# A change to a kernel

A Trainium2 kernel in Tile. Each change is traced through the code before it is run; then its result is given, and at the end why.

## The inputs

From the reference program:

~~~python
D_MODEL = 2048
BATCH = 1
SEQ = 256
DEPTH = 1
MIX_WIDTH = D_MODEL
ATTN_WIDTH = MIX_WIDTH // 2
CONV_WIDTH = MIX_WIDTH - ATTN_WIDTH
HEAD_DIM = 128
N_HEADS = ATTN_WIDTH // HEAD_DIM
CONV_GROUP = 128
N_CONV_GROUPS = CONV_WIDTH // CONV_GROUP
CONV_K = 3
IN_WIDTH = 3 * ATTN_WIDTH + 3 * CONV_WIDTH
MOBA_BLOCK = 256
MOBA_TOPK = 3
Q_CHUNK = 32
D_FF = 5632
FFN_CONV_K = 3
EPS = 1e-6
NEG_INF = -1e30
kernel_name = "hybrid_moba_shortconv_convffn_block"
_drawn_inputs = setup_inputs
def setup_inputs(seed: int = 0) -> dict:
    key = jax.random.key(seed)
    ks = jax.random.split(key, 20)
    f32 = jnp.float32
    nrm = lambda k, shape, s: jax.random.normal(k, shape, f32) * s
    gain = lambda k, shape: 1.0 + 0.02 * jax.random.normal(k, shape, f32)
    return {
        "x": jax.random.normal(ks[0], (BATCH, SEQ, D_MODEL), f32),
        "c": jax.random.normal(ks[1], (BATCH, D_MODEL), f32),
        "w_ada": nrm(ks[2], (DEPTH, D_MODEL, 6 * D_MODEL), 0.5 * D_MODEL ** -0.5),
        "b_ada": nrm(ks[3], (DEPTH, 6 * D_MODEL), 0.02),
        "norm1_g": gain(ks[4], (DEPTH, D_MODEL)),
        "w_in": nrm(ks[5], (DEPTH, D_MODEL, IN_WIDTH), D_MODEL ** -0.5),
        "q_norm_g": gain(ks[6], (DEPTH, HEAD_DIM)),
        "k_norm_g": gain(ks[7], (DEPTH, HEAD_DIM)),
        "conv_w": nrm(ks[8], (DEPTH, CONV_K, CONV_WIDTH), CONV_K ** -0.5),
        "conv_b": nrm(ks[9], (DEPTH, CONV_WIDTH), 0.02),
        "attn_out_g": gain(ks[10], (DEPTH, ATTN_WIDTH)),
        "conv_out_g": gain(ks[11], (DEPTH, CONV_WIDTH)),
        "w_out": nrm(ks[12], (DEPTH, MIX_WIDTH, D_MODEL), MIX_WIDTH ** -0.5),
        "norm2_g": gain(ks[13], (DEPTH, D_MODEL)),
        "w_ffn_up": nrm(ks[14], (DEPTH, D_MODEL, 2 * D_FF), D_MODEL ** -0.5),
        "ffn_conv_w": nrm(ks[15], (DEPTH, FFN_CONV_K, 2 * D_FF), FFN_CONV_K ** -0.5),
        "ffn_conv_b": nrm(ks[16], (DEPTH, 2 * D_FF), 0.02),
        "w_ffn_down": nrm(ks[17], (DEPTH, D_FF, D_MODEL), D_FF ** -0.5),
    }
def setup_inputs(seed=0):
    import zlib
    import numpy as np
    out = dict(_drawn_inputs(seed))
    spreads = {}
    factors = {'norm1_g': 7.366,
     'q_norm_g': 8.0,
     'k_norm_g': 8.0,
     'conv_b': 8.0,
     'attn_out_g': 8.0,
     'conv_out_g': 8.0,
     'norm2_g': 8.0,
     'ffn_conv_b': 8.0}
    for name, (base, spread) in spreads.items():
        noise = np.random.default_rng([zlib.crc32(name.encode()), seed]).standard_normal(out[name].shape)
        drawn = base * np.exp(spread * noise) if base else spread * noise
        out[name] = __import__('jax').numpy.asarray(drawn.astype(out[name].dtype))
    for name, factor in factors.items():
        out[name] = (out[name] * factor).astype(out[name].dtype)
    return out
~~~

## The kernel

This version passes the check below.

~~~python
from contextlib import ExitStack
import concourse.bass as bass
import concourse.tile as tile
from concourse import mybir
from concourse.masks import make_identity
from concourse._compat import with_exitstack
F32 = mybir.dt.float32
F32R = mybir.dt.float32r
AF = mybir.ActivationFunctionType
ALU = mybir.AluOpType
AX = mybir.AxisListType
P = 128
D = 2048
S = 256
NK = D // P
ATT = 1024
HD = 128
NH = 8
DFF = 5632
EPS = 1e-6
SCALE = HD ** -0.5
NEG = -1e30
SH1, SC1, G1, SH2, SC2, G2 = range(6)
@with_exitstack
def tile_block(
    ctx: ExitStack,
    tc: tile.TileContext,
    x, c, w_ada, b_ada, norm1_g, w_in, q_norm_g, k_norm_g, conv_w, conv_b,
    attn_out_g, conv_out_g, w_out, norm2_g, w_up, fcw, fcb, w_down, out,
):
    nc = tc.nc
    mm = nc.tensor.matmul
    act = nc.scalar.activation
    V = nc.vector
    const = ctx.enter_context(tc.tile_pool(name="const", bufs=1))
    sb = ctx.enter_context(tc.tile_pool(name="sb", bufs=1))
    ps = ctx.enter_context(tc.tile_pool(name="ps", bufs=1, space=bass.MemoryType.PSUM))
    ctx.enter_context(tc.manual_schedule())
    def bank(name):
        return ps.tile([P, 512], F32, tag="b", bufs=8, name=name)
    def t2k(name, dt=F32):
        return sb.tile([P, 512], dt, tag="t2k", bufs=N_T2K, name=name)
    def t1k(name, dt=F32):
        return sb.tile([P, 256], dt, tag="t1k", bufs=N_T1K, name=name)
    def small(n, name):
        return sb.tile([P, n], F32, tag="small", bufs=16, name=name, padded_shape=[P, 32])
    N_T2K, N_T1K, N_RAW, N_HL = 52, 8, 4, 3
    def rows(name, srcs):
        n = sum(r for _, r in srcs)
        t = const.tile([n, P], F32, name=name)
        at = 0
        for src, r in srcs:
            nc.scalar.dma_start(t[at:at + r, :], src.rearrange("(r p) -> r p", p=P))
            at += r
        return t, n
    vc, _ = rows("vc", [(c[0], 16)])
    ident = const.tile([P, P], F32, name="ident")
    make_identity(nc, ident)
    ones = const.tile([P, P], F32, name="ones")
    nc.vector.memset(ones, 1.0)
    c32 = const.tile([P, P], F32, name="c32")
    nc.vector.memset(c32, 1.0 / 32.0)
    mask = const.tile([P, 384], F32, name="mask")
    nc.gpsimd.memset(mask, 0.0)
    for a in (0, 256):
        nc.gpsimd.affine_select(out=mask[:, a:a + 128], in_=mask[:, a:a + 128],
                                compare_op=ALU.is_ge, fill=NEG, base=0,
                                pattern=[[-1, 128]], channel_multiplier=1)
    def to_cols(v, n, name):
        p = bank("pv_" + name)
        nc.tensor.transpose(p[:, :n], v[:n, :], ident[:n, :n])
        t = const.tile([P, n], F32, name=name)
        V.tensor_copy(t, p[:, :n])
        return t
    def rsqrt_a(ss, n, scale):
        m, t = small(n, "rsm"), small(n, "rst")
        V.tensor_scalar(m, ss, scale, EPS, op0=ALU.mult, op1=ALU.add)
        act(t, m, AF.Sqrt)
        return m, t
    def rsqrt_b(r, m, t):
        V.reciprocal(out=r, in_=t)
        V.scalar_tensor_tensor(out=t, in0=r, scalar=-0.5, in1=r, op0=ALU.mult, op1=ALU.mult)
        V.tensor_tensor(out=t, in0=t, in1=m, op=ALU.mult)
        V.scalar_tensor_tensor(out=r, in0=t, scalar=1.5, in1=r, op0=ALU.add, op1=ALU.mult)
    def rsqrt(r, ss, n, scale):
        rsqrt_b(r, *rsqrt_a(ss, n, scale))
    pending, ready = [], []
    def want(issue):
        pending.append(issue)
    def load_next():
        if pending:
            t = sb.tile([P, 4, 512], F32, tag="raw", bufs=N_RAW, name="raw")
            pending.pop(0)(t)
            ready.append(t)
    def take():
        t = ready.pop(0)
        return t
    def w_load(w, k0, nk, cols):
        def issue(t):
            if len(cols) == 1:
                a, n = cols[0]
                nc.sync.dma_start(
                    t[:, :nk, :n], w[0, k0 * P:(k0 + nk) * P, a:a + n].rearrange("(k p) f -> p k f", p=P))
            else:
                at = 0
                for a, n in cols:
                    nc.sync.dma_start(
                        t[:, :nk, at:at + n],
                        w[0, k0 * P:(k0 + nk) * P, a:a + n].rearrange("(k p) f -> p k f", p=P))
                    at += n
        return issue
    splits, halfway = [], []
    def split_hi(nk):
        t = take()
        hi = sb.tile([P, 4, 512], F32R, tag="hi", bufs=N_HL, name="hi")
        act(hi[:, :nk], t[:, :nk], AF.Copy)
        halfway.append((t, hi, nk))
    def split_lo():
        t, hi, nk = halfway.pop(0)
        lo = sb.tile([P, 4, 512], F32R, tag="lo", bufs=N_HL, name="lo")
        V.tensor_tensor(out=lo[:, :nk], in0=t[:, :nk], in1=hi[:, :nk].bitcast(F32), op=ALU.subtract)
        splits.append((hi, lo))
        load_next()
    csil = const.tile([P, NK], F32, name="csil")
    crep = const.tile([P, NK, 32], F32, name="crep")
    A1 = const.tile([P, NK], F32, name="A1")
    B1 = const.tile([P, NK], F32, name="B1")
    A2 = const.tile([P, NK], F32, name="A2")
    B2 = const.tile([P, NK], F32, name="B2")
    class Ada:
        def __init__(self, part, c0, pe, n=512):
            self.part, self.c0, self.pe, self.n = part, c0, pe, n
            self.rows = 2048 // n
            self.tiles = NK // self.rows
            self.nch = n // P
            self.acc = None
        def want(self, r):
            a = self.part * D + self.c0 * P
            k0 = r * self.rows
            def issue(t):
                nc.sync.dma_start(self.view(t), w_ada[0, k0 * P:(k0 + self.rows) * P, a:a + self.n]
                                  .rearrange("(k p) f -> p k f", p=P))
            return issue
        def view(self, t):
            return t.rearrange("p a b -> p (a b)").rearrange("p (k f) -> p k f", f=self.n)
        def consume(self, r):
            t = self.view(take())
            if self.pe:
                if r == 0:
                    self.acc = bank(f"ada{self.part}_{self.c0}")[:, :self.n]
                for j in range(self.rows):
                    q = 32 * (j % 4)
                    mm(self.acc[q:q + 32, :], crep[:, self.rows * r + j, :], t[:, j, :],
                       start=(r == 0 and j < 4), stop=(r == self.tiles - 1 and j >= self.rows - 4),
                       tile_position=(0, q))
            else:
                if r == 0:
                    self.acc = t2k(f"ada{self.part}_{self.c0}")[:, :self.n]
                for j in range(self.rows):
                    i = self.rows * r + j
                    if i == 0:
                        V.tensor_scalar(self.acc, t[:, j, :], csil[:, i:i + 1], None, op0=ALU.mult)
                    else:
                        V.scalar_tensor_tensor(out=self.acc, in0=t[:, j, :], scalar=csil[:, i:i + 1],
                                               in1=self.acc, op0=ALU.mult, op1=ALU.add)
            load_next()
        def evac(self):
            if self.pe:
                ev = t2k(f"adae{self.part}_{self.c0}")[:, :self.n]
                act(ev, self.acc, AF.Copy)
                self.acc = ev
            if self.part in (G1, G2):
                self.bias = t2k(f"gb{self.part}_{self.c0}")
                a = self.part * D + self.c0 * P
                nc.sync.dma_start(self.bias, b_ada[0:1, a:a + self.n].to_broadcast([P, self.n]))
        def cols(self):
            m = self.nch
            p = bank(f"adac{self.part}_{self.c0}")
            for k in range(m):
                nc.tensor.transpose(p[:, k * P:(k + 1) * P], self.acc[:, k * P:(k + 1) * P], ident)
            z = small(4, "adaz")[:, :m]
            if self.pe:
                V.tensor_reduce(out=z, in_=p[:, :self.n].rearrange("p (k j r) -> p k j r", j=4, r=32)[:, :, :, 0],
                                axis=AX.X, op=ALU.add)
            else:
                for k in range(m):
                    act(self.acc[:, k * P:(k + 1) * P], p[:, k * P:(k + 1) * P], AF.Copy,
                        accum_out=z[:, k:k + 1])
            b = bcol[:, self.part * NK + self.c0:self.part * NK + self.c0 + m]
            s = slice(self.c0, self.c0 + m)
            if self.part in (SH1, SH2):
                V.tensor_tensor(out=(B1 if self.part == SH1 else B2)[:, s], in0=z, in1=b, op=ALU.add)
            else:
                A, g = (A1, g1n) if self.part == SC1 else (A2, g2n)
                V.scalar_tensor_tensor(out=z, in0=z, scalar=1.0, in1=b, op0=ALU.add, op1=ALU.add)
                V.tensor_tensor(out=A[:, s], in0=z, in1=g[:, s], op=ALU.mult)
        def spread(self):
            p = bank(f"adab{self.part}_{self.c0}")
            mm(p, c32 if self.pe else ones, self.acc, start=True, stop=True)
            V.tensor_tensor(out=self.bias, in0=p, in1=self.bias, op=ALU.add)
            gB[self.part, self.c0 // 4] = self.bias
    gB = {}
    slots, tasks, extra = [], {}, {}
    def at(i, f, *a):
        tasks.setdefault(i, []).append((f, a))
    hT = {}
    pacc = {}
    mainp = {}
    QK = ["q0", "k0", "v0", "q1", "k1", "v1"]
    CV = ["c0", "x0", "g0", "c1", "x1", "g1"]
    COL = {"q0": 0, "q1": 1, "k0": 2, "k1": 3, "v0": 4, "v1": 5, "g0": 6, "g1": 7, "c0": 8, "c1": 9,
           "x0": 10, "x1": 11}
    ORDER = QK + CV
    SLICES = [(0, 4), (4, 10), (10, 16)]
    def halves(v):
        return v[:, :256], v[:, 256:]
    def mm_tok(key, hi, lo, kts, nk, first, last, by_t=False):
        if first:
            mainp[key] = [bank(f"m{key}{t}") for t in range(2)]
        order = [(k, t) for t in range(2) for k in range(nk)] if by_t else [(k, t) for k in range(nk) for t in range(2)]
        for k, t in order:
            o = mainp[key][t]
            a, b = (v[:, t * P:(t + 1) * P] for v in kts[k])
            mm(o, a, hi[:, k], start=(first and k == 0), stop=False)
            mm(o, a, lo[:, k], start=False, stop=False)
            mm(o, b, hi[:, k], start=False, stop=(last and k == nk - 1))
    def evac_in(f, si):
        for t in range(2):
            p = mainp[f, si][t]
            if si == 0:
                pacc[f, t] = t2k(f"pa_{f}{t}")
                act(pacc[f, t], p, AF.Copy)
            else:
                V.tensor_tensor(out=pacc[f, t], in0=p, in1=pacc[f, t], op=ALU.add)
    in_last = {}
    for si, (ka, kb) in enumerate(SLICES):
        for f in ORDER:
            n = 4 if kb - ka == 4 else 3
            for k in range(ka, kb, n):
                first, last = k == ka, k + n == kb
                def go(hi, lo, f=f, si=si, k=k, n=n, first=first, last=last):
                    mm_tok((f, si), hi, lo, [halves(hT[k + j]) for j in range(n)], n, first, last)
                slots.append((w_load(w_in, k, n, [(COL[f] * 512, 512)]), n, go))
            at(len(slots), evac_in, f, si)
            if si == 2:
                in_last[f] = len(slots)
    N_IN = len(slots)
    mixT = {}
    x1, x1T = {}, {}
    ss2 = const.tile([P, 4, 2], F32, name="ss2")
    rAC = {}
    def load_x():
        for t in range(2):
            for f in range(4):
                x1[t, f] = t2k(f"x1_{t}{f}")
                nc.sync.dma_start(x1[t, f], x[0, t * P:(t + 1) * P, f * 512:(f + 1) * 512])
    def evac_a(f):
        for t in range(2):
            y = t2k(f"y{f}{t}")
            V.scalar_tensor_tensor(out=y, in0=mainp["A", f][t], scalar=rAC["A"][:, t:t + 1], in1=gB[G1, f],
                                   op0=ALU.mult, op1=ALU.mult)
            V.tensor_tensor(out=x1[t, f], in0=y, in1=x1[t, f], op=ALU.add)
    def evac_c(f):
        for t in range(2):
            y = t2k(f"z{f}{t}")
            V.scalar_tensor_tensor(out=y, in0=mainp["C", f][t], scalar=rAC["C"][:, t:t + 1], in1=gB[G1, f],
                                   op0=ALU.mult, op1=ALU.mult)
            V.tensor_tensor(out=x1[t, f], in0=y, in1=x1[t, f], op=ALU.add)
    def evac_out(f):
        ys = [t2k(f"y{f}{t}") for t in range(2)]
        for t in range(2):
            act(ys[t], mainp["A", f][t], AF.Copy, scale=rAC["A"][:, t:t + 1])
        for t in range(2):
            y = ys[t]
            V.scalar_tensor_tensor(out=y, in0=mainp["C", f][t], scalar=rAC["C"][:, t:t + 1], in1=y,
                                   op0=ALU.mult, op1=ALU.add)
            V.tensor_tensor(out=y, in0=y, in1=gB[G1, f], op=ALU.mult)
            V.tensor_tensor(out=x1[t, f], in0=y, in1=x1[t, f], op=ALU.add)
    def sq_out(f):
        for t in range(2):
            act(t2k("x1s"), x1[t, f], AF.Square, accum_out=ss2[:, f, t:t + 1])
    def tr_out(f):
        for h in range(2):
            p = bank(f"x1t{f}{h}")
            for k in range(2):
                for t in range(2):
                    nc.tensor.transpose(p[:, k * 256 + t * P:k * 256 + (t + 1) * P],
                                        x1[t, f][:, (2 * h + k) * P:(2 * h + k + 1) * P], ident)
            x1T[f * 2 + h] = t2k(f"x1T{f}{h}")
            act(x1T[f * 2 + h], p, AF.Copy)
    def ss_part():
        V.tensor_reduce(out=ss2[:, 3], in_=ss2[:, :3].rearrange("p f t -> p t f"), axis=AX.X, op=ALU.add)
        V.tensor_scalar(ss2[:, 3], ss2[:, 3], 1.0 / D, EPS, op0=ALU.mult, op1=ALU.add)
        act(small(2, "pre"), ss2[:, 3], AF.Sqrt)
    seq = [(g, part, k) for part, k0 in (("A", 0), ("C", 8)) for k in (k0, k0 + 4) for g in (0, 1)]
    seq += [(g, part, k) for g in (2, 3) for part, k0 in (("A", 0), ("C", 8)) for k in (k0, k0 + 4)]
    for n, (f, part, k) in enumerate(seq):
        def go(hi, lo, part=part, f=f, k=k, tf=n == len(seq) - 1):
            mm_tok((part, f), hi, lo, [halves(mixT[k + j]) for j in range(4)], 4, k % 8 == 0, k % 8 == 4, tf)
        slots.append((w_load(w_out, k, 4, [(f * 512, 512)]), 4, go))
        i = len(slots)
        if f < 3 and k == 12:
            at(i, evac_out, f)
            at(i + 1, sq_out, f)
            at(i + 2, tr_out, f)
        elif f == 3 and k == 4:
            at(i, evac_a, f)
            at(i, ss_part)
    N_OUT = len(slots)
    h2T, gT, zp = {}, {}, {}
    rB = const.tile([P, 256], F32, name="rB")
    def norm2():
        m, q, r = small(2, "n2m"), small(2, "n2q"), small(2, "n2r")
        for t in range(2):
            act(t2k("x1s"), x1[t, 3], AF.Square, accum_out=q[:, t:t + 1])
        V.scalar_tensor_tensor(out=m, in0=q, scalar=1.0 / D, in1=ss2[:, 3], op0=ALU.mult, op1=ALU.add)
        act(q, m, AF.Sqrt)
        rsqrt_b(r, m, q)
        d = t1k("n2d")
        for t in range(2):
            V.tensor_scalar(d[:, t * P:(t + 1) * P], ident, r[:, t:t + 1], None, op0=ALU.mult)
        p = bank("n2b")
        mm(p[:, :256], ones, d, start=True, stop=True)
        V.tensor_copy(rB, p[:, :256])
    def h2_chunks(ks):
        ts = {}
        for n in range(len(ks) + 1):
            if n < len(ks):
                k = ks[n]
                xt = x1T[k // 2][:, (k % 2) * 256:(k % 2) * 256 + 256]
                t = ts[k] = t1k("h2f")
                V.scalar_tensor_tensor(out=t, in0=xt, scalar=A2[:, k:k + 1], in1=rB, op0=ALU.mult, op1=ALU.mult)
                h2T[k] = t2k(f"h2_{k}", F32R)
                act(h2T[k][:, :256], t, AF.Identity, bias=B2[:, k:k + 1])
            if n:
                k = ks[n - 1]
                V.scalar_tensor_tensor(out=h2T[k][:, 256:], in0=ts[k], scalar=B2[:, k:k + 1],
                                       in1=h2T[k][:, :256].bitcast(F32), op0=ALU.add, op1=ALU.subtract)
    at(N_OUT, evac_c, 3)
    at(N_OUT, norm2)
    at(N_OUT, h2_chunks, range(8))
    at(N_OUT + 1, tr_out, 3)
    ub, uy = {}, {}
    def up_sum(grp):
        new = grp not in ub
        c = [t2k(f"ub{grp}") for _ in range(2)]
        for ft in range(4):
            act(c[ft // 2][:, (ft % 2) * 256:(ft % 2) * 256 + 256], zp[grp][ft][:, 256:], AF.Copy)
        for ft in range(4):
            d = c[ft // 2][:, (ft % 2) * 256:(ft % 2) * 256 + 256]
            V.tensor_tensor(out=d, in0=zp[grp][ft][:, :256], in1=d, op=ALU.add)
        if new:
            ub[grp] = c
        else:
            for a, b in zip(ub[grp], c):
                V.tensor_tensor(out=a, in0=a, in1=b, op=ALU.add)
        del zp[grp]
    def up_conv(grp):
        uy[grp] = [t2k(f"uy{grp}") for _ in range(2)]
        for w in range(2):
            for j in range(2):
                i = w * 44 + 2 * grp + j
                b, y = (v[w][:, j * 256:(j + 1) * 256] for v in (ub[grp], uy[grp]))
                act(y, b, AF.Identity, bias=fcols[3][:, i:i + 1], scale=fcols[2][:, i:i + 1])
        for w in range(2):
            for j in range(2):
                i = w * 44 + 2 * grp + j
                b, y = (v[w][:, j * 256:(j + 1) * 256] for v in (ub[grp], uy[grp]))
                V.scalar_tensor_tensor(out=y[:, 1:], in0=b[:, :255], scalar=fcols[1][:, i:i + 1], in1=y[:, 1:],
                                       op0=ALU.mult, op1=ALU.add)
                V.scalar_tensor_tensor(out=y[:, 2:], in0=b[:, :254], scalar=fcols[0][:, i:i + 1], in1=y[:, 2:],
                                       op0=ALU.mult, op1=ALU.add)
        del ub[grp]
        act(uy[grp][0], uy[grp][0], AF.Silu)
    def up_gate(grp):
        g, u = uy.pop(grp)
        V.tensor_tensor(out=g, in0=g, in1=u, op=ALU.mult)
        hi, lo = t2k(f"gh{grp}", F32R), t2k(f"gl{grp}", F32R)
        act(hi, g, AF.Copy)
        V.tensor_tensor(out=lo, in0=g, in1=hi.bitcast(F32), op=ALU.subtract)
        for j in range(2):
            gT[2 * grp + j] = (hi[:, j * 256:(j + 1) * 256], lo[:, j * 256:(j + 1) * 256])
    dacc = {}
    def evac_down(seg, f):
        for t in range(2):
            p = mainp["D", seg, f][t]
            if seg == 0:
                dacc[t, f] = t2k(f"da{t}{f}")
                act(dacc[t, f], p, AF.Copy)
            elif seg < len(SEGS) - 1:
                V.tensor_tensor(out=dacc[t, f], in0=p, in1=dacc[t, f], op=ALU.add)
            else:
                y = t2k(f"d{f}{t}")
                V.tensor_tensor(out=y, in0=p, in1=gB[G2, f], op=ALU.mult)
                V.tensor_tensor(out=y, in0=y, in1=x1[t, f], op=ALU.add)
                nc.sync.dma_start(out[0, t * P:(t + 1) * P, f * 512:(f + 1) * 512], y)
    def gate_down(f):
        for t in range(2):
            V.tensor_tensor(out=dacc[t, f], in0=dacc[t, f], in1=gB[G2, f], op=ALU.mult)
            V.tensor_tensor(out=x1[t, f], in0=dacc[t, f], in1=x1[t, f], op=ALU.add)
    SEGS = [(0, 8), (8, 13), (13, 18), (18, 22)]
    for seg, (ga, gb_) in enumerate(SEGS):
        for ks in ([(0, 8), (8, 16)] if seg == 0 else [(0, 16)]):
            if ks == (8, 16):
                UP_2 = len(slots)
            for grp in range(ga, gb_):
                for k in range(ks[0], ks[1], 4):
                    def go(hi, lo, grp=grp, k=k, ks=ks):
                        if k == ks[0]:
                            zp[grp] = [bank(f"z{grp}_{ft}") for ft in range(4)]
                        for j in range(4):
                            xt = h2T[k + j]
                            first, last = k + j == ks[0], k + j == ks[1] - 1
                            for ft in range(4):
                                o = zp[grp][ft]
                                wh, wl = hi[:, j, ft * P:(ft + 1) * P], lo[:, j, ft * P:(ft + 1) * P]
                                if last:
                                    mm(o[:, :256], wl, xt[:, :256], start=False, stop=False)
                                mm(o, wh, xt, start=first, stop=last)
                                if not last:
                                    mm(o[:, :256], wl, xt[:, :256], start=False, stop=False)
                    slots.append((w_load(w_up, k, 4, [(grp * 256, 256), (DFF + grp * 256, 256)]), 4, go))
                at(len(slots), up_sum, grp)
                if ks[1] == 16:
                    d = grp // 2 if seg == 0 else 0
                    at(len(slots) + 1 + d, up_conv, grp)
                    at(len(slots) + 2 + d, up_gate, grp)
        ka, kb = 2 * ga, 2 * gb_
        if seg == len(SEGS) - 1:
            for f in range(4):
                at(len(slots) - 8 + 2 * f, gate_down, f)
        if seg == 1:
            UP_3 = len(slots)
        cuts = {16: (4, 4, 4, 4), 10: (4, 3, 3), 8: (3, 3, 2)}[kb - ka]
        parts = []
        for f in range(0, 4, 2):
            k = ka
            for n in cuts:
                parts += [(f, k, n), (f + 1, k, n)]
                k += n
        for f, k, n in parts:
            def go(hi, lo, seg=seg, f=f, k=k, n=n, ka=ka, kb=kb):
                mm_tok(("D", seg, f), hi, lo, [gT[k + j] for j in range(n)], n, k == ka, k + n == kb)
            slots.append((w_load(w_down, k, n, [(f * 512, 512)]), n, go))
            if k + n == kb:
                at(len(slots), evac_down, seg, f)
    def over(a, b, groups):
        n, total = 0, sum(g.tiles for g in groups)
        for g in groups:
            for r in range(g.tiles):
                s = a + n * (b - a) // total
                extra.setdefault(s, []).append((g, r))
                n += 1
            at(s + 1, g.evac)
            at(s + 2, g.spread if g.part in (G1, G2) else g.cols)
            if g.part in (SH1, SH2):
                ks = range(g.c0, g.c0 + g.nch)
                if g.part == SH1:
                    at(s + 3, h_chunks, ks)
                elif g.c0 >= 8:
                    at(s + 3, h2_chunks, ks)
    ada_init = [Ada(SC1, 0, True), Ada(SH1, 0, True)]
    def h_chunks(ks):
        ts = {}
        for n in range(len(ks) + 1):
            if n < len(ks):
                k = ks[n]
                xt = xnT[k // 2][:, (k % 2) * 256:(k % 2) * 256 + 256]
                t = ts[k] = t1k("hf")
                V.tensor_scalar(t, xt, A1[:, k:k + 1], B1[:, k:k + 1], op0=ALU.mult, op1=ALU.add)
                hT[k] = t2k(f"h{k}", F32R)
                act(hT[k][:, :256], t, AF.Copy)
            if n:
                k = ks[n - 1]
                V.tensor_tensor(out=hT[k][:, 256:], in0=ts[k], in1=hT[k][:, :256].bitcast(F32), op=ALU.subtract)
    over(0, 10, [Ada(SC1, 4, True), Ada(SH1, 4, False), Ada(SC1, 8, True, 256), Ada(SH1, 8, False, 256)])
    over(10, 31, [Ada(SC1, 10, False, 256), Ada(SH1, 10, False, 256), Ada(SC1, 12, False), Ada(SH1, 12, False)])
    over(31, 60, [Ada(G1, 0, False), Ada(G1, 4, True), Ada(G1, 8, True), Ada(G1, 12, True),
                  Ada(SC2, 0, True), Ada(SH2, 0, True)])
    over(60, 73, [Ada(SC2, 4, False), Ada(SH2, 4, False), Ada(SC2, 8, True)])
    over(N_OUT - 2, UP_2 - 4, [Ada(SH2, 8, True), Ada(SC2, 12, True), Ada(SH2, 12, True)])
    over(UP_3, UP_3 + 32, [Ada(G2, 4 * i, False) for i in range(4)])
    ssq = const.tile([P, 32], F32, name="ssq")
    rqk = const.tile([P, 32], F32, name="rqk")
    ssA = const.tile([P, 2], F32, name="ssA")
    def col(which, t, h):
        return (h // 4) * 16 + (0 if which == "q" else 8) + t * 4 + h % 4
    def qk_stat(f):
        which, half = f[0], int(f[1])
        for t in range(2):
            y = t2k("sqj")
            for j in range(4):
                i = col(which, t, 4 * half + j)
                act(y[:, j * P:(j + 1) * P], pacc[f, t][:, j * P:(j + 1) * P], AF.Square,
                    accum_out=ssq[:, i:i + 1])
    def qk_rs(half):
        return ssq[:, 16 * half:16 * half + 16], rqk[:, 16 * half:16 * half + 16]
    rs = {}
    def qk_root(half):
        rs[half] = rsqrt_a(qk_rs(half)[0], 16, 1.0 / HD)
    def qk_norm(half):
        rsqrt_b(qk_rs(half)[1], *rs[half])
        for w in "qk":
            for t in range(2):
                i = col(w, t, 4 * half)
                p3 = pacc[f"{w}{half}", t].rearrange("p (h d) -> p h d", d=HD)
                V.tensor_tensor(out=p3, in0=p3, in1=rqk[:, i:i + 4].unsqueeze(2).to_broadcast([P, 4, HD]),
                                op=ALU.mult)
    att = {}
    def att_t(h):
        p = bank(f"at{h}")
        for i, w in enumerate("qk"):
            for t in range(2):
                nc.tensor.transpose(p[:, i * 256 + t * P:i * 256 + (t + 1) * P],
                                    pacc[f"{w}{h // 4}", t][:, (h % 4) * P:(h % 4 + 1) * P], ident)
        qT, kT = t1k("qT"), t1k("kT")
        act(qT, p[:, :256], AF.Copy, scale=gq)
        V.tensor_scalar(kT, p[:, 256:], gk, None, op0=ALU.mult)
        att[h] = [qT, kT]
    def att_s(h):
        qT, kT = att[h]
        p = bank(f"as{h}")
        mm(p[:, :128], qT[:, :128], kT[:, :128], start=True, stop=True)
        mm(p[:, 128:384], qT[:, 128:], kT, start=True, stop=True)
        s = t2k("s")[:, :384]
        V.tensor_tensor(out=s, in0=p[:, :384], in1=mask, op=ALU.add)
        m, z = small(2, "m"), small(2, "z")
        V.reduce_max(out=m[:, 0:1], in_=s[:, :128], axis=AX.X)
        V.reduce_max(out=m[:, 1:2], in_=s[:, 128:], axis=AX.X)
        V.tensor_scalar(m, m, -SCALE, None, op0=ALU.mult)
        act(s[:, :128], s[:, :128], AF.Exp, bias=m[:, 0:1], scale=SCALE, accum_out=z[:, 0:1])
        act(s[:, 128:], s[:, 128:], AF.Exp, bias=m[:, 1:2], scale=SCALE, accum_out=z[:, 1:2])
        att[h] = s, z
    def att_n(h):
        s, z = att[h]
        r = small(2, "r")
        V.reciprocal(out=r, in_=z)
        V.tensor_scalar(s[:, :128], s[:, :128], r[:, 0:1], None, op0=ALU.mult)
        V.tensor_scalar(s[:, 128:], s[:, 128:], r[:, 1:2], None, op0=ALU.mult)
        att[h] = s
    def att_p(h):
        s = att[h]
        p = bank(f"ap{h}")
        for j in range(3):
            nc.tensor.transpose(p[:, j * P:(j + 1) * P], s[:, j * P:(j + 1) * P], ident)
        pt = t2k("pt")[:, :384]
        act(pt, p[:, :384], AF.Copy)
        att[h] = pt
    def mix_tile(k, src, gcol):
        mixT[k] = t2k(f"mix{k}", F32R)
        act(mixT[k][:, :256], src, AF.Copy, scale=gcol)
        q = t1k("sq")
        act(q, src, AF.Square)
        V.scalar_tensor_tensor(out=mixT[k][:, 256:], in0=src, scalar=gcol,
                               in1=mixT[k][:, :256].bitcast(F32), op0=ALU.mult, op1=ALU.subtract)
        return q
    def att_o(h):
        pt = att[h]
        p = bank(f"ao{h}")
        v = [pacc[f"v{h // 4}", t][:, (h % 4) * P:(h % 4 + 1) * P] for t in range(2)]
        mm(p[:, :256], v[0], pt[:, :256], start=True, stop=False)
        mm(p[:, 128:256], v[1], pt[:, 256:], start=False, stop=True)
        att[h] = (p, mix_tile(h, p[:, :256], gA[:, h:h + 1]))
    def att_q(h):
        p, q = att.pop(h)
        for t in range(2):
            mm(p[:, 256 + t:257 + t], q[:, t * P:(t + 1) * P], ones[:, 0:1], start=True, stop=True)
        if h == 0:
            V.tensor_copy(ssA, p[:, 256:258])
        else:
            V.tensor_tensor(out=ssA, in0=p[:, 256:258], in1=ssA, op=ALU.add)
    def out_norm(w, s):
        r = const.tile([P, 2], F32, name="r" + w)
        rsqrt(r, s, 2, 1.0 / ATT)
        rAC[w] = r
    for half in range(2):
        for w in "qk":
            at(in_last[f"{w}{half}"], qk_stat, f"{w}{half}")
        at(in_last[f"k{half}"] + 1, qk_root, half)
        at(in_last[f"k{half}"] + 2, qk_norm, half)
        s0 = in_last[f"v{half}"] + 2
        for j in range(4):
            h = 4 * half + j
            for i, f in enumerate((att_t, att_s, att_n, att_p, att_o, att_q)):
                at(s0 + 3 * j // 2 + i, f, h)
    at(s0 + 10, out_norm, "A", ssA)
    ssC = const.tile([P, 2], F32, name="ssC")
    cv, cq = {}, {}
    def conv_p(half):
        for t in range(2):
            a, b = pacc[f"c{half}", t], pacc[f"x{half}", t]
            V.tensor_tensor(out=a, in0=a, in1=b, op=ALU.mult)
    def tr_tok(f, h):
        p = bank(f"tr{f}{h}")
        for k in range(2):
            for t in range(2):
                nc.tensor.transpose(p[:, k * 256 + t * P:k * 256 + (t + 1) * P],
                                    pacc[f, t][:, (2 * h + k) * P:(2 * h + k + 1) * P], ident)
        return p
    def conv_c(half, h):
        p = tr_tok(f"c{half}", h)
        for k in range(2):
            i = 4 * half + 2 * h + k
            s = p[:, k * 256:(k + 1) * 256]
            y = t1k("cv")
            act(y, s, AF.Identity, bias=cb[:, i:i + 1], scale=cw[2][:, i:i + 1])
            V.scalar_tensor_tensor(out=y[:, 1:], in0=s[:, :255], scalar=cw[1][:, i:i + 1], in1=y[:, 1:],
                                   op0=ALU.mult, op1=ALU.add)
            V.scalar_tensor_tensor(out=y[:, 2:], in0=s[:, :254], scalar=cw[0][:, i:i + 1], in1=y[:, 2:],
                                   op0=ALU.mult, op1=ALU.add)
            cv[i] = y
    def conv_g(half, h):
        p = tr_tok(f"g{half}", h)
        for k in range(2):
            y = cv[4 * half + 2 * h + k]
            V.tensor_tensor(out=y, in0=p[:, k * 256:(k + 1) * 256], in1=y, op=ALU.mult)
    def conv_m(half, h):
        for k in range(2):
            i = 4 * half + 2 * h + k
            cq[i] = mix_tile(8 + i, cv.pop(i), gC[:, i:i + 1])
    def conv_q(half):
        p = bank(f"cq{half}")
        for j in range(4):
            q = cq.pop(4 * half + j)
            for t in range(2):
                mm(p[:, t * 4 + j:t * 4 + j + 1], q[:, t * P:(t + 1) * P], ones[:, 0:1], start=True, stop=True)
        r = small(2, "cqs")
        V.tensor_reduce(out=r, in_=p[:, :8].rearrange("p (t j) -> p t j", t=2), axis=AX.X, op=ALU.add)
        if half == 0:
            V.tensor_copy(ssC, r)
        else:
            V.tensor_tensor(out=ssC, in0=r, in1=ssC, op=ALU.add)
    for half in range(2):
        s = in_last[f"x{half}"]
        at(s, conv_p, half)
        at(s + 1, conv_c, half, 0)
        at(s + 2, conv_c, half, 1)
        s = in_last[f"g{half}"]
        at(s + 1, conv_g, half, 0)
        at(s + 2, conv_g, half, 1)
        at(s + 2, conv_m, half, 0)
        at(s + 3, conv_m, half, 1)
        at(s + 4, conv_q, half)
    at(N_IN + 5, out_norm, "C", ssC)
    at(N_IN + 2, load_x)
    LA = 2
    consume = []
    steps = [("a", g, r) for g in ada_init for r in range(g.tiles)]
    consume += steps[:-1] + [("w", 0), steps[-1], ("w", 1)]
    for i in range(len(slots)):
        if i + LA < len(slots):
            consume.append(("w", i + LA))
        consume += [("a", g, r) for g, r in extra.get(i, [])]
    for e in consume:
        want(slots[e[1]][0] if e[0] == "w" else e[1].want(e[2]))
    load_next()
    load_next()
    xr = []
    for t in range(2):
        r = sb.tile([P, 4, 512], F32, tag="hi", bufs=N_HL, name="xr").rearrange("p a b -> p (a b)")
        nc.sync.dma_start(r, x[0, t * P:(t + 1) * P, :])
        xr.append(r)
    load_next()
    load_next()
    ccol = to_cols(vc, 16, "ccol")
    act(csil, ccol, AF.Silu)
    v1, n1 = rows("v1", [(norm1_g[0], 16), (norm2_g[0], 16), (conv_w[0, 0], 8), (conv_w[0, 1], 8),
                         (conv_w[0, 2], 8), (conv_b[0], 8), (attn_out_g[0], 8), (conv_out_g[0], 8),
                         (q_norm_g[0], 1), (k_norm_g[0], 1)])
    v2, n2 = rows("v2", [(b_ada[0], 96)])
    V.tensor_copy(crep, csil.unsqueeze(2).to_broadcast([P, NK, 32]))
    for _, g, r in steps[:4]:
        g.consume(r)
    v1c = to_cols(v1, n1, "v1c")
    bcol = to_cols(v2, n2, "bcol")
    g1n, g2n = v1c[:, 0:16], v1c[:, 16:32]
    cw = [v1c[:, 32 + 8 * k:40 + 8 * k] for k in range(3)]
    cb, gA, gC = v1c[:, 56:64], v1c[:, 64:72], v1c[:, 72:80]
    gq, gk = v1c[:, 80:81], v1c[:, 81:82]
    s = small(8, "n1s")
    junk = [t2k("j1") for _ in range(4)]
    for t in range(2):
        for j in range(4):
            act(junk[j], xr[t][:, j * 512:(j + 1) * 512], AF.Square, accum_out=s[:, 4 * t + j:4 * t + j + 1])
    s2 = small(2, "n1t")
    V.tensor_reduce(out=s2, in_=s.rearrange("p (t j) -> p t j", t=2), axis=AX.X, op=ALU.add)
    r1 = small(2, "n1r")
    rsqrt(r1, s2, 2, 1.0 / D)
    for t in range(2):
        V.tensor_scalar(xr[t], xr[t], r1[:, t:t + 1], None, op0=ALU.mult)
    for _, g, r in steps[4:6]:
        g.consume(r)
    xnT = {}
    for j in range(8):
        p = bank(f"xn{j}")
        for k in range(2):
            for t in range(2):
                nc.tensor.transpose(p[:, k * 256 + t * P:k * 256 + (t + 1) * P],
                                    xr[t][:, (2 * j + k) * P:(2 * j + k + 1) * P], ident)
        xnT[j] = t2k(f"xnT{j}")
        act(xnT[j], p, AF.Copy)
    for _, g, r in steps[6:-1]:
        g.consume(r)
    split_hi(slots[0][1])
    split_lo()
    steps[-1][1].consume(steps[-1][2])
    for g in ada_init:
        g.evac()
    for g in ada_init:
        g.cols()
    h_chunks(range(4))
    split_hi(slots[1][1])
    split_lo()
    vf = [rows(f"vf{k}", [(src, 88)])[0] for k, src in
          enumerate((fcw[0, 0], fcw[0, 1], fcw[0, 2], fcb[0]))]
    fcols = []
    def ffn_cols():
        for k, v in enumerate(vf):
            fcols.append(to_cols(v, 88, f"fc{k}"))
    at(6, ffn_cols)
    for i in range(len(slots)):
        if i + LA < len(slots):
            split_hi(slots[i + LA][1])
        for f, a in tasks.pop(i, []):
            f(*a)
        if i + LA < len(slots):
            split_lo()
        hi, lo = splits.pop(0)
        slots[i][2](hi, lo)
        for g, r in extra.get(i, []):
            g.consume(r)
    for i in sorted(tasks):
        for f, a in tasks[i]:
            f(*a)
_INS = ['x', 'c', 'w_ada', 'b_ada', 'norm1_g', 'w_in', 'q_norm_g', 'k_norm_g', 'conv_w', 'conv_b',
        'attn_out_g', 'conv_out_g', 'w_out', 'norm2_g', 'w_ffn_up', 'ffn_conv_w', 'ffn_conv_b',
        'w_ffn_down']
_OUTS = [((1, 256, 2048), 'float32')]
def kernel(**inputs):
    import numpy as _np
    import concourse.bacc as _bacc
    import concourse.tile as _tile
    from concourse import mybir as _mybir
    from concourse.bass_utils import run_bass_kernel_spmd as _run
    nc = _bacc.Bacc("TRN2", target_bir_lowering=False, num_devices=1)
    arrays, args = {}, []
    for name in _INS:
        a = _np.ascontiguousarray(inputs[name])
        arrays[f"in_{name}_dram"] = a
        args.append(nc.dram_tensor(f"in_{name}_dram", a.shape, _mybir.dt.from_np(a.dtype), kind="ExternalInput").ap())
    for i, (shape, dtype) in enumerate(_OUTS):
        dt = _mybir.dt.from_np(_np.dtype(dtype))
        args.append(nc.dram_tensor(f"out_{i}_dram", shape, dt, kind="ExternalOutput").ap())
    with _tile.TileContext(nc) as tc:
        tile_block(tc, *args)
    r = _run(nc, [arrays], core_ids=[0])
    got = tuple(r.results[0][f"out_{i}_dram"] for i in range(len(_OUTS)))
    return got[0]
~~~

## The check

Each version is built for the chip and then run in the instruction-level simulator with its race detector on. The run must end, and the outputs must be finite and agree with the reference within bounds. A version can fail by a data race, a semaphore race, a deadlock, NaN or inf, wrong values, a read of memory that it has not written, or a refusal by the build. The simulator fills memory that was never written with NaN and refuses most reads of bytes that still belong to an earlier tile. Tile gives a tile its slot at its first write; tiles of one tag take their slots in the order in which the code first writes them, while other ready work may be reordered; a deadlock over slots is found when the kernel is built.

## Change 1, to the kernel above

~~~diff
--- before.py
+++ after.py
@@ -408,17 +408,19 @@
                     def go(hi, lo, grp=grp, k=k, ks=ks):
                         if k == ks[0]:
                             zp[grp] = [bank(f"z{grp}_{ft}") for ft in range(4)]
-                        for j in range(4):
+                        order = [(j, ft) for ft in range(4) for j in range(4)]
+                        if grp == 0:
+                            order.sort()
+                        for j, ft in order:
                             xt = h2T[k + j]
                             first, last = k + j == ks[0], k + j == ks[1] - 1
-                            for ft in range(4):
-                                o = zp[grp][ft]
-                                wh, wl = hi[:, j, ft * P:(ft + 1) * P], lo[:, j, ft * P:(ft + 1) * P]
-                                if last:
-                                    mm(o[:, :256], wl, xt[:, :256], start=False, stop=False)
-                                mm(o, wh, xt, start=first, stop=last)
-                                if not last:
-                                    mm(o[:, :256], wl, xt[:, :256], start=False, stop=False)
+                            o = zp[grp][ft]
+                            wh, wl = hi[:, j, ft * P:(ft + 1) * P], lo[:, j, ft * P:(ft + 1) * P]
+                            if last:
+                                mm(o[:, :256], wl, xt[:, :256], start=False, stop=False)
+                            mm(o, wh, xt, start=first, stop=last)
+                            if not last:
+                                mm(o[:, :256], wl, xt[:, :256], start=False, stop=False)
                     slots.append((w_load(w_up, k, 4, [(grp * 256, 256), (DFF + grp * 256, 256)]), 4, go))
                 at(len(slots), up_sum, grp)
                 if ks[1] == 16:
@@ -444,13 +446,17 @@
             slots.append((w_load(w_down, k, n, [(f * 512, 512)]), n, go))
             if k + n == kb:
                 at(len(slots), evac_down, seg, f)
-    def over(a, b, groups):
+    def over(a, b, groups, weave=False):
         n, total = 0, sum(g.tiles for g in groups)
-        for g in groups:
-            for r in range(g.tiles):
-                s = a + n * (b - a) // total
-                extra.setdefault(s, []).append((g, r))
-                n += 1
+        todo = [(r / g.tiles, i, g, r) for i, g in enumerate(groups) for r in range(g.tiles)]
+        if weave:
+            todo.sort(key=lambda e: e[:2])
+        for _, i, g, r in todo:
+            s = a + n * (b - a) // total
+            extra.setdefault(s, []).append((g, r))
+            n += 1
+            if r < g.tiles - 1:
+                continue
             at(s + 1, g.evac)
             at(s + 2, g.spread if g.part in (G1, G2) else g.cols)
             if g.part in (SH1, SH2):
@@ -475,9 +481,9 @@
                 V.tensor_tensor(out=hT[k][:, 256:], in0=ts[k], in1=hT[k][:, :256].bitcast(F32), op=ALU.subtract)
     over(0, 10, [Ada(SC1, 4, True), Ada(SH1, 4, False), Ada(SC1, 8, True, 256), Ada(SH1, 8, False, 256)])
     over(10, 31, [Ada(SC1, 10, False, 256), Ada(SH1, 10, False, 256), Ada(SC1, 12, False), Ada(SH1, 12, False)])
-    over(31, 60, [Ada(G1, 0, False), Ada(G1, 4, True), Ada(G1, 8, True), Ada(G1, 12, True),
-                  Ada(SC2, 0, True), Ada(SH2, 0, True)])
-    over(60, 73, [Ada(SC2, 4, False), Ada(SH2, 4, False), Ada(SC2, 8, True)])
+    over(31, 36, [Ada(G1, 0, False), Ada(G1, 4, True)], True)
+    over(36, 60, [Ada(G1, 8, True), Ada(G1, 12, True), Ada(SC2, 0, True), Ada(SH2, 0, True), Ada(SC2, 4, True)])
+    over(60, 73, [Ada(SH2, 4, False), Ada(SC2, 8, True)], True)
     over(N_OUT - 2, UP_2 - 4, [Ada(SH2, 8, True), Ada(SC2, 12, True), Ada(SH2, 12, True)])
     over(UP_3, UP_3 + 32, [Ada(G2, 4 * i, False) for i in range(4)])
     ssq = const.tile([P, 32], F32, name="ssq")
@@ -642,7 +648,7 @@
         at(s + 3, conv_m, half, 1)
         at(s + 4, conv_q, half)
     at(N_IN + 5, out_norm, "C", ssC)
-    at(N_IN + 2, load_x)
+    at(50, load_x)
     LA = 2
     consume = []
     steps = [("a", g, r) for g in ada_init for r in range(g.tiles)]
~~~

### Trace

1. The diff, hunk by hunk.
 - Up projection `go`: the (j, ft) nest becomes ft-outer for `grp != 0` and stays j-outer for `grp == 0`. It touches the four `zp[grp]` banks, `hi`, `lo` and `h2T`.
 - `over`: a flattened `todo` list with optional `weave`, which interleaves groups. It touches `extra`, `tasks`, raw-tile order and the lifetimes of `acc`.
 - The `over` calls: G1_0 and G1_4 woven over 31..36; five PE groups over 36..60, with SC2_4 now `True`; SH2_4 (`False`) and SC2_8 (`True`) woven over 60..73.
 - `load_x` moves from `N_IN + 2` to 50: eight t2k tiles earlier.

2. Slot numbers. Slice (0,4) gives 12 slots, (4,10) gives 24 and (10,16) gives 24, so `N_IN` = 60. `seq` has 8 + 8 entries, so `N_OUT` = 76. `in_last` is q0 38, k0 40, v0 42, q1 44, k1 46, v1 48, c0 50, x0 52, g0 54, c1 56, x1 58, g1 60.

3. Does the new matmul order break accumulation? Take grp 1, k=0: ft=0 with j=0..3, then ft=1, and so on. Bank `zp[1][0]` gets its `start=first` matmul at j=0, then lo onto columns :256, then the rest. With k=4 and ks=(0,8), j=3 is last: lo first, then hi with `stop=True`. Each ft owns a whole bank, so one bank's start clears no other group's bits, as the Trainium skill's PSUM page has the zero region limited to the bank. `order.sort()` on (j, ft) pairs restores the old nest for grp 0. `order` is local. The arithmetic is the same.

4. Does unwoven `over` behave as before? `todo` is built group by group, `s` uses the same formula, and `if r < g.tiles - 1: continue` leaves the `at` calls to the last tile with its own `s`. Identical.

5. Can raw tiles be taken in the wrong order? `consume` is built from `extra.get(i, [])` after ("w", i+LA), and the main loop does `split_hi` and then `g.consume` over the same list. Woven groups appear in both in one order, and each carries its own `acc`. The set of Ada objects is complete: G1 ×4, SC2 0, 4, 8, SH2 0, 4. This holds.

6. Weave at 31..36: s = 31 + n*5//8 gives 31,31,32,32,33,34,34,35. G1_0 ends at 34 (evac 35, spread 36); G1_4 ends at 35 (evac 36, spread 37). The G1_4 bank lives from 31 to 36 beside at most four main banks and short transpose banks. It fits in 8.

7. The 36..60 groups: s = 36 + n*24//20. G1_8 ends at 39, G1_12 at 44, SC2_0 at 49, SH2_0 at 54, SC2_4 at 58 with evac 59 and cols 60. SC2_4 is `True`, and `cols` uses the matching j/r reduction. Banks are one ada accumulator plus two to four main banks, plus attention, whose pages are at most about one `at`/`as`/`ap` tile at a time and one or two `ao` tiles, plus short banks for the conv transposes, `conv_q`, `cols` and `spread`. No overrun shows here.

8. `load_x` at 50: is t2k (52) exceeded? At slot 50, hT[10..15] is 6, and pacc is 24 less q0 and k0 (last read by `att_t` of head 3 at 48), so 20. x1 is 8, the gB bias tiles 4, and mixT about 2: 40. Score, pt, square junk and an ada evacuation add a handful. By 56, pacc is down to about 8 while mixT rises to about 12, so the total does not climb past that. The count stays below 52.

9. Weave at 60..73. Eight tiles, s = 60 + n*13//8: 60, 61, 63, 64, 66, 68, 69, 71. The sort key (r/4, i) alternates, so SH2_4 takes 60, 63, 66, 69 and SC2_8 takes 61, 64, 68, 71. SC2_8 is on PE: at r == 0 `self.acc = bank(...)` is first written in slot 61, and its last reader is `act(ev, self.acc, AF.Copy)` in `evac` at task 72. So one bank is held from 61 to 72.

10. Main banks in those slots, from `seq`: 60 (0,A,0), 61 (1,A,0), 62 (0,A,4), 63 (1,A,4), 64 (0,C,8), 65 (1,C,8), 66 (0,C,12), 67 (1,C,12). `mm_tok` with `first` (k % 8 == 0) takes two banks: A0 at 60, A1 at 61, C0 at 64, C1 at 65. `evac_out(0)` is at 67 and reads both A0 and C0; `evac_out(1)` is at 68. Nothing else reads A0 or A1 earlier.

11. Count. After 61: A0 2, A1 2, SC2_8 1 = 5. Slot 64's `conv_q` adds a bank and frees it after its reduction. C0 brings the standing count to 7. In slot 65 the first C1 matmul (t=0) takes the eighth bank, and the next first write (t=1) needs a ninth of `bufs=8`. The old schedule gave SC2_8 n=8..11, meaning s=68..71, after both releases; its earlier partners were `False` and used t2k. That accounts for eight being enough before.

12. Can any bank be released while C1 t=1 waits? A1 needs slot 67. The SC2_8 bank needs its matmuls in 68 and 71, which are later too. The code runs under `tc.manual_schedule()`, so written order should stand on TensorE. Only a departure from the written order, such as the copies of A0 going ahead of those splits on ScalarE, would free a bank, and the manual schedule speaks against that.

13. Remaining: SH2_4 evac 70, cols 71; SC2_8 cols 73. A2 and B2 chunks 0..7 are ready before `h2_chunks(range(8))` at 76, and columns 8..11 of A2 before their own chunk call. No stale read is found.

14. Weighing: the arithmetic, raw-tile order, t2k count and coefficient timing hold. The ninth PSUM bank at slot 65 does not: its release depends on matmuls behind it. The forecast is a slot deadlock found when the kernel is built, with a small chance that reordering rescues it.

Verdict before the run: it deadlocks (chance of passing: 6 in 100).

### Result

The version deadlocked.

~~~text
DeadlockException: Deadlock detected!
Tile m('C', 1)1_3349 (needed by I-3353, InstMatmult from kernel.py::224) is waiting for a slot of tag 'b' of pool 'ps' (bufs=8); all of that tag's slots are held by ada4_8_3183, m('A', 0)0_3111, m('A', 0)1_3112, m('A', 1)0_3157, m('A', 1)1_3158, m('C', 0)0_3301, m('C', 0)1_3302, m('C', 1)0_3348.
Tile hi_3374 (needed by I-3375, InstActivation from kernel.py::116) is waiting for a slot of tag 'hi' (without tag= or offset=, a tile's tag is its name) of pool 'sb' (bufs=3); all of that tag's slots are held by hi_3237, hi_3283, hi_3333.
Tile raw_3378 (needed by I-3379, InstDMACopy from kernel.py::141) is waiting for a slot of tag 'raw' (without tag= or offset=, a tile's tag is its name) of pool 'sb' (bufs=4); all of that tag's slots are held by raw_3281, raw_3299, raw_3331, raw_3346.
If the tiles on a line above must be live at the same time, raise bufs= for their tag or give some of them another tag.
  line 760, in kernel: with _tile.TileContext(nc) as tc:
~~~

## Trying a fix

Step 11 found this fault: `m('C', 1)1` is its ninth tile, and `ada4_8` is SC2_8's accumulator among the eight holders. The `raw` line is a likely consequence; the `hi` line is one too, but it also holds up the copies of A0 in `evac_out(0)` on ScalarE. The repair keeps the weave and moves that accumulator to t2k; unweaving would put SH2_4's `cols` bank at 66.

~~~diff
--- before.py
+++ after.py
@@ -484,5 +484,5 @@
     over(31, 36, [Ada(G1, 0, False), Ada(G1, 4, True)], True)
     over(36, 60, [Ada(G1, 8, True), Ada(G1, 12, True), Ada(SC2, 0, True), Ada(SH2, 0, True), Ada(SC2, 4, True)])
-    over(60, 73, [Ada(SH2, 4, False), Ada(SC2, 8, True)], True)
+    over(60, 73, [Ada(SH2, 4, False), Ada(SC2, 8, False)], True)
     over(N_OUT - 2, UP_2 - 4, [Ada(SH2, 8, True), Ada(SC2, 12, True), Ada(SH2, 12, True)])
     over(UP_3, UP_3 + 32, [Ada(G2, 4 * i, False) for i in range(4)])
~~~

A0, A1, C0 and C1 then fill exactly eight banks at slot 65, once `conv_q` has released its own, and `evac_out(0)` follows without another bank request. The t2k accumulator lives from 61 to 73 beside about 40 tiles at most, below 52. `cols` and `evac` already handle `False` for SH2_4. The remaining risk is a later fault, in the up projection, that this deadlock hid; the change there keeps its bank count, so a pass is likely. Chance of passing: 90 in 100.

The patched version passed the check.

The run confirms that the deadlock is gone and that no later fault showed; it was not run on a chip. The patch cures the fault, since the accumulator no longer claims a bank. It keeps the woven order but gives up the TensorE sum for SC2_8, so both groups of that call now accumulate on VectorE. Starting that call after `evac_out(0)` at 67 is another place to mend, untested.

## Why change 1 failed

A bank of tag `b` may wait at its first write only for releases that depend neither on that write nor on work held up behind it. The rule comes from the code, with its `tc.manual_schedule()`, and the message. The first kernel has the same late `evac_out`; it was protected because SC2_8 came last, at 68 to 71, after `evac_out(0)` and `evac_out(1)`.

On a chip. The build stops while the instructions are being ordered, so no program exists and nothing reaches a chip.

The trace in hindsight. The trace's forecast was right, and by the true cause: step 11's count decided it. Step 12's claim that no release can come first is confirmed, and its doubt about a departure from the written order is settled by the message.

One side number in step 8 is wrong: "mixT rises to about 12" by 56. `att_o` has run at 48, 49, 51, 52, 54 and 55 by then, giving 6, and `conv_m(0, 0)` at 56 adds 2, so 8; twelve is reached at 58. The verdict did not rest on it.

Step 7's attention banks ("at most about one") and step 8's "a handful" are estimates, not counts; the message shows no t2k shortage, and the patched version passed with one more t2k tile live from slot 61 until `evac` at 72.

To carry over. When interleaving or moving an accumulation that holds a PSUM bank across slots, count every bank live at each first write in written order, and check that the release it waits for depends neither on that write nor on work held up behind it, such as later matmuls on TensorE.
